# A change to a kernel

A Trainium2 kernel in raw Bass. Each change is traced through the code before it is run; then its result is given, and at the end why.

## The inputs

From the reference program:

~~~python
D_MODEL = 1024
BATCH = 1
SEQ = 256
DEPTH = 2
N_MIXERS = 2
N_A_LAYERS = (DEPTH + 1) // 2
N_B_LAYERS = DEPTH // 2
RMS_EPS = 1e-6
NEG_INF = -1e30
A_GROUPS = ((128, 1), (512, 4), (2048, 16))
A_N_GROUPS = len(A_GROUPS)
A_HEADS = 16
A_HEAD_DIM = D_MODEL // A_HEADS
A_WIDTH = A_HEADS * A_HEAD_DIM
A_IN_WIDTH = A_N_GROUPS * 3 * A_WIDTH
ROPE_THETA = 10000.0
B_HEADS = 4
B_KEY_DIM = D_MODEL // 2 // B_HEADS
B_VAL_DIM = D_MODEL // B_HEADS
B_QK_WIDTH = B_HEADS * B_KEY_DIM
B_V_WIDTH = B_HEADS * B_VAL_DIM
B_GATE_RANK = 16
B_GATE_TAU = 16.0
B_CHUNK = 64
B_IN_WIDTH = 2 * B_QK_WIDTH + 2 * B_V_WIDTH + 2 * B_GATE_RANK
FFN_HIDDEN = -(-8 * D_MODEL // (3 * 256)) * 256
DEPTH_2 = 1
CTX_LEN = 256
GRID_W = 64
ATTN_HEADS = 8
ATTN_KV_HEADS = 2
ATTN_GROUP = ATTN_HEADS // ATTN_KV_HEADS
HEAD_DIM = 128
ROPE_AXIS_DIM = HEAD_DIM // 2
Q_BLOCK = 128
GDN_HEADS = 8
GDN_DK = 128
GDN_DV = 128
GDN_CHUNK = 64
SHORT_CONV = 3
D_FF = 2816
FFN_CONV = 3
NORM_EPS = 1e-6
def setup_inputs(seed=0):
    out = dict(first_inputs(seed))
    for name, value in second_inputs(seed + 1).items():
        if name != "x":
            out[name + "_2"] = value
    return out
def setup_inputs(seed=0):
    import zlib
    import numpy as np
    out = dict(_drawn_inputs(seed))
    spreads = {}
    factors = {'a_q_norm': 8.0,
     'a_k_norm': 8.0,
     'b_gate_bias_f': 3.76,
     'b_gate_bias_b': 3.673,
     'b_out_norm': 15.504,
     'ctx_2': 19.087,
     'c_ctx_2': 10.196,
     'b_mod_2': 4.142,
     'q_norm_w_2': 200.0,
     'k_norm_w_2': 200.0,
     'a_log_2': 3.342,
     'gdn_norm_w_2': 41.039,
     'ffn_conv_b_2': 34.761}
    for name, (base, spread) in spreads.items():
        noise = np.random.default_rng([zlib.crc32(name.encode()), seed]).standard_normal(out[name].shape)
        drawn = base * np.exp(spread * noise) if base else spread * noise
        out[name] = jnp.asarray(drawn.astype(out[name].dtype))
    for name, factor in factors.items():
        out[name] = (out[name] * factor).astype(out[name].dtype)
    return out
~~~

## The kernel

This version passes the check below. Parts that the changes do not touch are left out, as marked.

~~~python
from contextlib import contextmanager
import concourse.bass as bass
from concourse import mybir
import numpy as np
F32 = mybir.dt.float32
F32R = mybir.dt.float32r
I32 = mybir.dt.int32
ALU = mybir.AluOpType
ACT = mybir.ActivationFunctionType
AX = mybir.AxisListType
P = 128
D = 1024
KT = D // P
SEQ = 256
TT = SEQ // P
EPS = 1e-6
CW = 512
HK = 4
A_GROUPS = ((128, 1), (512, 4), (2048, 16))
NG = len(A_GROUPS)
A_HEADS, A_HD = 16, 64
GLA_HEADS, GLA_DK, GLA_DV, GLA_RANK, GLA_TAU = 4, 128, 256, 16, 16.0
CHUNK = 64
NCH = SEQ // CHUNK
FF = 2816
FT = FF // P
N_FFC = FF // 256
NH2, KV2, HD2 = 8, 2, 128
# ... lines 29 to 36 stand in the diff
    c = {}
    c["ident"] = np.eye(P, dtype=f32)
    same = p[:, None] // CHUNK == p[None, :] // CHUNK
    c["gla_f"] = (same & (p[:, None] <= p[None, :])).astype(np.int32).view(f32)
    c["gla_b"] = (same & (p[:, None] > p[None, :])).astype(np.int32).view(f32)
    c["cum_f"] = (same & (p[:, None] <= p[None, :])).astype(f32)
    c["cum_b"] = (same & (p[:, None] >= p[None, :])).astype(f32)
    c["ones_bd"] = same.astype(f32)
    c["even"] = np.repeat((p[:, None] < CHUNK), P, 1).astype(f32)
    c["odd"] = np.repeat((p[:, None] >= CHUNK), P, 1).astype(f32)
    c["ones"] = np.ones((P, P), f32)
    c["neg_f"] = np.where(same & (p[:, None] <= p[None, :]), 0, -1e30).astype(f32)
    c["neg_b"] = np.where(same & (p[:, None] >= p[None, :]), 0, -1e30).astype(f32)
    for b in LEVELS:
        m = (p[:, None] // (2 * b) == p[None, :] // (2 * b)) & (p[:, None] // b != p[None, :] // b)
        c[f"level{b}"] = m.astype(f32)
    tok = np.arange(SEQ).reshape(TT, P).T.astype(f32)
    half = A_HD // 2
    inv = (10000.0 ** (-np.arange(half, dtype=f32) / half)).astype(f32)
# ... lines 56 to 59 left out
    both = []
    for ids in (tok // 64, tok % 64):
        a = (ids.astype(f32)[:, :, None] * inv).astype(f32)
        both.append((np.concatenate([np.cos(a)] * 2, -1), np.concatenate([-np.sin(a), np.sin(a)], -1)))
# ... lines 64 to 66 left out
def attention_masks():
    i, j = np.arange(SEQ)[:, None], np.arange(SEQ)[None, :]
    m = [np.where((abs(i - j) <= w // 2) & ((i - j) % d == 0), 0, -1e30) for w, d in A_GROUPS]
    m = np.stack(m, 1).astype(np.float32)
    return np.ascontiguousarray(m.reshape(TT, P, NG, SEQ).transpose(1, 0, 2, 3)).reshape(P, -1)
class Counter:
# ... lines 73 to 75 left out
    def inc(self, ins, by=1):
        ins.then_inc(self.sem, by)
        self.n += by
        return (self, self.n, self.var is not None)
    def now(self):
        return (self, self.n, self.var is not None)
    def back(self, k):
        return (self, max(self.n - k, 0), self.var is not None)
def w(eng, *marks):
    best = {}
    for m in marks:
        if m is not None and (m[0] not in best or best[m[0]][1] <= m[1]):
            best[m[0]] = m
    for c, v, moving in best.values():
        if moving and c.var is not None and c.per:
            eng.wait_ge(c.sem, c.var * c.per + v)
        elif v > 0:
            eng.wait_ge(c.sem, v)
def bc(ap, axis, n):
    ap = ap.unsqueeze(axis)
    shape = list(ap.shape)
    shape[axis] = n
    return ap.to_broadcast(shape)
def build(nc, ins, out, const_at, vec_at, row_at, stop=None):
    pe, act, dve, pool, sp = nc.tensor, nc.scalar, nc.vector, nc.gpsimd, nc.sync
    T, A, V, G = (Counter(nc, "s_" + n) for n in ("pe", "act", "dve", "pool"))
    raw_in = [Counter(nc, f"s_raw{i}") for i in range(2)]
    hi_ok = [Counter(nc, f"s_hi{i}") for i in range(2)]
    lo_ok = [Counter(nc, f"s_lo{i}") for i in range(2)]
    used = [Counter(nc, f"s_used{i}") for i in range(2)]
    L = Counter(nc, "s_small")
    stored = Counter(nc, "s_stored")
    counters = [T, A, V, G, *raw_in, *hi_ok, *lo_ok, *used]
    def w_apart(eng, *marks):
        w(eng, *marks)
        if eng is dve:
            dve.memset(unused[:, 0:1], 0.0)
        else:
            pool.tensor_tensor(unused[:, 2:3], unused[:, 1:2], unused[:, 1:2], ALU.add)
    @contextmanager
    def loop(n, chunks, **per):
        names = dict(pe=T, act=A, dve=V, pool=G)
        each = {c: 0 for c in counters}
        each.update({names[k]: v for k, v in per.items()})
        each.update({c: chunks for c in (*hi_ok, *lo_ok, *used)})
        each.update({c: 32 * chunks for c in raw_in})
        with nc.Fori(0, n) as i:
            for c in counters:
                c.var, c.per, c.top = i, each[c], c.n
            yield i
            made = {c.name: (c.n - c.top, c.per) for c in counters}
            assert all(a == b for a, b in made.values()), f"increments per iteration: {made}"
            for c in counters:
                c.n, c.var = c.top + n * c.per, None
    at = [nc.sbuf_base + (-nc.sbuf_base) % 64]
    def place(name, shape, dt=F32, offset=None):
        n = int(np.prod(shape[1:]))
        t = nc.alloc_sbuf_tensor_at(name, shape, dt, offset=at[0] if offset is None else offset)
        if offset is None:
            at[0] += 4 * n
        return t
    ps = nc.alloc_psum_tensor("ps", [P, 8, 512], F32)
    raw = place("raw", [P, 2, HK, CW])
# ... lines 139 to 147 left out
    unused, eps_col = small[:, 0:4], small[:, 4:5]
    xs = place("xs", [P, 4, KT, SEQ], F32R)
    arena_at = at[0]
    arena_n = (nc.sbuf_usable_end - arena_at) // 4 // 8 * 8
    hid = place("hid", [P, 2, FT, SEQ], F32R, offset=arena_at + 4 * (arena_n - 2 * FT * SEQ))
    XS = 4 * KT * SEQ
    wide = place("wide", [P, arena_n + XS], offset=arena_at - 4 * XS)
    print("arena", arena_n)
    class Carve:
        def __init__(self, start=0, end=arena_n):
            self.at, self.end = start, end
        def __call__(self, *shape):
            n = int(np.prod(shape))
            v = wide[:, XS + self.at:XS + self.at + n]
            self.at += n
            assert self.at <= self.end, (self.at, self.end)
            names = "abcdef"[:len(shape)]
            if len(shape) > 1:
                v = v.rearrange(f"p ({' '.join(names)}) -> p {' '.join(names)}", **dict(zip(names, shape)))
            return v
    def const(name):
        a, b = const_at[name]
        return cst[:, a:b]
# ... lines 171 to 173 left out
    def load_row(dst, name):
        a, b = row_at[name]
        L.inc(act.dma_start(dst, ins["rows"][a:b].partition_broadcast(P)), 16)
    ident = const("ident")
# ... lines 178 to 181 left out
    def request(source):
        if source is None:
            return
        for s in range(2):
            srcs, nk = source(s)
            w(sp, hi_ok[s].now(), lo_ok[s].now())
            for (k0, k1, c0, c1), src in srcs:
                raw_in[s].inc(sp.dma_start(raw[:, s, k0:k1, c0:c1], src), 16)
            w(act, raw_in[s].now(), used[s].now())
            hi_ok[s].inc(act.activation(whi[:, s, 0:nk, :], raw[:, s, 0:nk, :], ACT.Copy))
            w(dve, raw_in[s].now(), hi_ok[s].now())
            lo_ok[s].inc(dve.tensor_tensor(wlo[:, s, 0:nk, :], raw[:, s, 0:nk, :],
                                           whi[:, s, 0:nk, :].bitcast(F32), ALU.subtract))
    def cols(wmat, c0, k0=0, nks=(HK, HK)):
        def source(s):
            nk, kk = nks[s], k0 + (nks[0] if s else 0)
            h = nk // 2
            return [((j * h, (j + 1) * h, 0, CW),
                     wmat[(kk + j * h) * P:(kk + (j + 1) * h) * P, bass.ds(c0, CW)].rearrange("(k p) n -> p k n", p=P))
                    for j in range(2)], nk
        return source
    def gate_up(wmat, c):
        def source(s):
            return [((0, HK, 256 * j, 256 * (j + 1)),
                     wmat[s * HK * P:(s + 1) * HK * P, bass.ds(c * 256 + j * FF, 256)].rearrange("(k p) n -> p k n", p=P))
# ... lines 207 to 212 left out
    def chunk_tok(banks, tiles=(0, 1), width=CW):
        for s in range(2):
            w(pe, hi_ok[s].now(), lo_ok[s].now())
            for b, t in zip(banks, tiles):
# ... lines 217 to 223 left out
    def chunk_feat(banks, both=False):
        n = 2 * SEQ if both else SEQ
        for s in range(2):
            w(pe, hi_ok[s].now(), lo_ok[s].now())
            for mb, b in enumerate(banks):
                for k in range(HK):
# ... lines 230 to 234 left out
                    i_ = mm3(ps[:, b, 0:n], whi[:, s, k, mb * P:(mb + 1) * P],
                             wlo[:, s, k, mb * P:(mb + 1) * P], rh, rl,
# ... lines 237 to 239 left out
    def settle(*engs):
        for e in engs or (pe, act, dve, pool):
            w(e, T.now(), A.now(), V.now(), G.now(), used[0].now(), used[1].now())
    def rsqrt(dst, src):
        w(dve, A.inc(act.activation(dst, src, ACT.Sqrt, bias=eps_col)))
        return V.inc(dve.reciprocal(dst, dst))
# ... lines 246 to 251 left out
    def to_split(src, seq, stage, scale=None, shift=None):
        read = [None, None]
# ... lines 254 to 277 left out
    def norm_split(src, seq, c, scale, shift=None):
        st, sq, xn, stage = c(8), c(D), c(TT, D), c(2, 512)
# ... lines 280 to 374 left out
    def head_norm_rope(x, nh, hd, nt, cos, sin, dst, bufs, rope=True):
        sq, r, xn, a, b = bufs
# ... lines 377 to 410 left out
    def layer_a(nxt):
# ... lines 412 to 418 left out
        sq = c(1024)
# ... lines 420 to 432 left out
        def chunk(g, j, nxt_, ends):
            kind, half, gi = j // 2, j % 2, bass.ds(g, 1)
# ... lines 435 to 462 left out
        S, E, ET = (c(2, NG * SEQ) for _ in range(3))
# ... lines 464 to 471 left out
        scale = A_HD ** -0.5
        with loop(A_HEADS // 2, 0, pe=1 + 3 * 4, act=2 + 2 * 4, dve=1 + 5 * 4, pool=0) as hp:
# ... lines 474 to 496 left out
            def scores(u):
# ... lines 498 to 505 left out
                sc = ps[:, b:b + 2, :].rearrange("p a b -> p (a b)")[:, 0:NG * SEQ]
# ... lines 507 to 543 left out
    def layer_b(nxt):
# ... lines 545 to 569 left out
        for j in range(4):
            dst = (v, r)[j // 2]
# ... lines 572 to 597 left out
        bias = vcol("gla_bias").rearrange("p (d h) -> p d h", d=2)
# ... lines 599 to 605 left out
        A.inc(act.activation(t2, t2, ACT.Exp, scale=-1.0))
        w(act, A.now())
        A.inc(act.activation(t2, t2, ACT.Ln, bias=1.0))
# ... lines 609 to 635 left out
        act.activation(e2, t2, ACT.Exp, scale=-1.0)
        A.inc(act.activation(e3, e3, ACT.Exp))
        o = c(TT, VW)
        qd, kd, ke = c(2, SEQ), c(2, SEQ), c(2, SEQ)
        kt = [c(2, TT, P) for _ in range(2)]
        AT = c(TT, P)
        S = c(2, NCH, GLA_DV)
# ... lines 643 to 647 left out
        mf, mb = const("gla_f").bitcast(I32), const("gla_b").bitcast(I32)
        with loop(GLA_HEADS, 0, pe=4 + TT, act=1, dve=2 + 2 + 2 * (NCH - 1) + TT) as h:
# ... lines 650 to 652 left out
            for d in range(2):
                e = [x[:, d, hs] for x in (e1, e2, e3)]
                qh, kh = (x[:, bass.ds(h, 1), :].rearrange("p a n -> p (a n)") for x in (qT, kT_))
# ... lines 656 to 664 left out
            for q in range(2):
                rr = slice(64 * q, 64 * q + 64)
# ... lines 667 to 680 left out
            for d in range(2):
                for j in range(NCH - 1):
                    n = j if d == 0 else NCH - 1 - j
                    slot = ps[:, 2 + d * 2 + j // 2, (j % 2) * SEQ:(j % 2 + 1) * SEQ]
# ... lines 685 to 687 left out
                for j in range(NCH - 1):
                    n = j if d == 0 else NCH - 1 - j
                    to = n + 1 if d == 0 else n - 1
# ... lines 691 to 711 left out
        sq, st = e1.rearrange("p a b -> p (a b)"), dec.rearrange("p a b -> p (a b)")
# ... lines 713 to 727 left out
    def modulation(nxt):
# ... lines 729 to 731 left out
        bias, sil, wide_c, rows = c(6, D), c(2, KT), c(KT, SEQ), c(2, CW)
# ... lines 733 to 767 left out
    def attention_2(akv_next, o):
# ... lines 769 to 772 left out
        tk, tq = c(2, NT2, HD2), c(2, TT, HD2)
        gk, gq = c(HD2), c(HD2)
        sq = c(1024)
        bufs = (sq, c(16), c(1024), c(1024), sq)
        kT = c(KV2, NT2 * P)
        settle(act)
        load_row(gk, "k_norm")
        load_row(gq, "q_norm")
        cosv = const("cos_2").rearrange("p (t d) -> p t d", t=TT)
        sinv = const("sin_2").rearrange("p (t d) -> p t d", t=TT)
        settle(pool)
        w(pool, L.now())
        for tab, gain in ((tk, gk), (tq, gq)):
            for t in range(TT):
                pool.tensor_tensor(tab[:, 0, t, :], cosv[:, t, :], gain, ALU.mult)
                for s_ in range(4):
                    o_, i_ = slice(s_ * 32, s_ * 32 + 32), slice((s_ ^ 1) * 32, (s_ ^ 1) * 32 + 32)
                    pool.tensor_tensor(tab[:, 1, t, o_], sinv[:, t, o_], gain[:, i_], ALU.mult)
        for t in range(TT, NT2):
            pool.tensor_copy(tk[:, 0, t, :], gk)
        G.inc(pool.memset(tk[:, 1, TT:NT2, :], 0.0))
# ... lines 794 to 796 left out
        w(dve, m, G.now())
        head_norm_rope(ps[:, 0:4, 0:256], KV2, HD2, NT2, tk[:, 0], tk[:, 1],
                       lambda t: k[:, t, :].rearrange("p (h d) -> p h d", d=HD2), bufs)
        w(act, V.now())
        A.inc(act.activation(v, ps[:, 0:4, 256:512], ACT.Copy))
# ... lines 802 to 809 left out
        settle(pe)
        for g in range(KV2):
            for t in range(NT2):
                i_ = pe.transpose(ps[:, g, t * P:(t + 1) * P], k[:, t, g * HD2:(g + 1) * HD2], ident)
        w(dve, T.inc(i_))
        V.inc(dve.tensor_copy(kT, ps[:, 0:2, :]))
        c.at = 0 + NT2 * 512 + 2048
        stg, qT = c(TT, CW), c(TT, CW)
        E, ET = c(2, CW), c(2, CW)
        mx, ngm, l, rl = (c(8) for _ in range(4))
        assert c.at <= NT2 * 512 + 2048 + 1536 + 256 + 1024 * 3 + 16
        settle(act, dve)
        scale = HD2 ** -0.5
        with loop(KV2, 0, pe=1 + 8 * 3, act=1 + 8 * 1, dve=1 + 8 * 5) as g:
            gcols = bass.ds(g * CW, CW)
            w(act, T.now())
            A.inc(act.activation(stg, q[:, :, gcols], ACT.Copy))
            w(pe, A.now(), V.now())
            for t in range(TT):
                for h in range(GROUP2):
                    i_ = pe.transpose(ps[:, t, h * P:(h + 1) * P], stg[:, t, h * P:(h + 1) * P], ident)
# ... lines 831 to 833 left out
            def scores(u):
                h, t, par = u // 2, u % 2, u % 2
                w(pe, V.now() if u < 2 else state[u - 2]["exp"])
                i_ = pe.matmul(ps[:, 2 + par, :], qT[:, t, h * P:(h + 1) * P],
                               kT[:, bass.ds(g, 1), :].rearrange("p a n -> p (a n)"), start=True, stop=True)
                w(dve, T.inc(i_), A.now())
                V.inc(dve.tensor_reduce(mx[:, u:u + 1], ps[:, 2 + par, :], AX.X, ALU.max))
                w(dve, V.now())
                V.inc(dve.tensor_scalar(ngm[:, u:u + 1], mx[:, u:u + 1], -scale, None, ALU.mult))
                w(act, V.now(), T.now())
                state[u] = {"exp": A.inc(act.activation(E[:, par, :], ps[:, 2 + par, :], ACT.Exp, bias=ngm[:, u:u + 1],
                                                        scale=scale, accum_out=l[:, u:u + 1]))}
            def values(u):
                h, t, par = u // 2, u % 2, u % 2
                w(pe, state[u]["exp"], V.now() if u < 2 else state[u - 2]["out"])
                for j in range(NT2):
                    i_ = pe.transpose(ps[:, 4 + par, j * P:(j + 1) * P], E[:, par, j * P:(j + 1) * P], ident)
# ... lines 851 to 853 left out
                V.inc(dve.reciprocal(rl[:, u:u + 1], l[:, u:u + 1]))
                w(pe, m_)
                for j in range(NT2):
                    i_ = pe.matmul(ps[:, 6 + par, 0:P], ET[:, par, j * P:(j + 1) * P], v[:, j, bass.ds(g * HD2, HD2)],
                                   start=(j == 0), stop=(j == NT2 - 1))
                w(dve, T.inc(i_), V.now())
                state[u]["out"] = V.inc(dve.tensor_scalar(o[:, t, bass.ds(g * CW + h * P, P)], ps[:, 6 + par, 0:P],
# ... lines 861 to 866 left out
    def gdn_inputs(qkv, nxt):
        w_in, c0 = ins["w_in_2"][0], 512
        settle()
        c = Carve(start=24 * 512, end=arena_n - 2048)
        y, z = c(4, 2, SEQ), c(4, 2, SEQ)
        taps_all = vcol("gdn_conv").rearrange("p (b t) -> p b t", t=3)
        def one(ci, par, after, ends):
# ... lines 874 to 876 left out
            request(after)
            taps = ccur[:, par, 0:12].rearrange("p (b t) -> p b t", t=3)
            w(pool, V.now(), A.now())
            G.inc(pool.tensor_copy(taps, taps_all[:, bass.ds(ci * 4, 4), :]))
            xq = ps[:, b0:b0 + 4, :].rearrange("p b (s n) -> p b s n", s=2)
            w(act, m, G.now(), V.now(), A.now())
            for q in range(4):
                i_ = act.activation(y[:, q], xq[:, q], ACT.Copy, scale=taps[:, q, 1:2])
            w(dve, A.inc(i_), V.now())
            for q in range(4):
                dve.scalar_tensor_tensor(z[:, q, :, 1:SEQ], xq[:, q, :, 0:SEQ - 1], taps[:, q, 0:1], y[:, q, :, 1:SEQ],
                                         ALU.mult, ALU.add)
            V.inc(dve.tensor_copy(z[:, :, :, 0:1], y[:, :, :, 0:1]))
            w(dve, V.now())
            for q in range(4):
                dve.scalar_tensor_tensor(y[:, q, :, 0:SEQ - 1], xq[:, q, :, 1:SEQ], taps[:, q, 2:3],
                                         z[:, q, :, 0:SEQ - 1], ALU.mult, ALU.add)
            V.inc(dve.tensor_copy(y[:, :, :, SEQ - 1:SEQ], z[:, :, :, SEQ - 1:SEQ]))
            w(act, V.now())
            A.inc(act.activation(qkv[:, bass.ds(ci * 4, 4), :], y.rearrange("p b s n -> p b (s n)"), ACT.Silu))
        with loop(2, 2, act=4, dve=4, pool=2) as i:
            for par in range(2):
                ends = (V.back(2), A.back(2))
# ... lines 900 to 909 stand in the diff
        load_row(dt, "dt_bias")
        settle(pe, dve)
        w(pe, L.now())
        w(dve, L.now())
        for k in range(KT):
            pe.matmul(ps[0:32, 0, :], wz[:, k, :], xs[:, 0:4:2, k, :].bitcast(F32), start=(k == 0), stop=False)
# ... lines 916 to 929 stand in the diff
        A.inc(act.activation(t2, t1, ACT.Abs))
        w(act, A.now())
        A.inc(act.activation(t2, t2, ACT.Exp, scale=-1.0))
        act.activation(a_log, a_log, ACT.Exp)
        w(act, A.now())
        A.inc(act.activation(t2, t2, ACT.Ln, bias=1.0))
        w(dve, A.now())
        V.inc(dve.scalar_tensor_tensor(t1, t1, 0.0, t2, ALU.max, ALU.add))
        w(dve, V.now())
        V.inc(dve.scalar_tensor_tensor(la, t1, -1.0, bc(a_log, 1, NT2), ALU.mult, ALU.mult))
        w(pe, V.now())
        flat = la.rearrange("p t n -> p (t n)")
        for j, name in enumerate(("cum_f", "cum_b", "ones_bd", "even", "odd")):
            i_ = pe.matmul(ps[:, 2 + j, 0:64], const(name), flat, start=True, stop=True)
        m = T.inc(i_)
# ... lines 945 to 951 stand in the diff
        w(act, V.now())
        act.activation(kinds[:, 2], kinds[:, 0], ACT.Exp)
        act.activation(kinds[:, 3], t1, ACT.Exp)
# ... lines 955 to 1143 stand in the diff
        ctx = Carve(start=8192)(TT, D)
        w(act, V.now())
        L.inc(act.dma_start(ctx, ins["ctx_2"][0].rearrange("(t p) d -> p t d", p=P)), 16)
        w(act, L.now())
        w(dve, L.now())
        norm_split(ctx, 1, Carve(), modcol[:, 1, :, 1], modcol[:, 0, :, 1])
        norm_split(resid, 0, Carve(), modcol[:, 1, :, 0], modcol[:, 0, :, 0])
        attn = Carve(start=arena_n - 2048)(TT, D)
        attention_2(cols(w_in, 512), attn)
        if stop == 10:
            return attn
        Z0 = 4640
        c = Carve()
# ... lines 1157 to 1164 stand in the diff
        if stop == 12:
            return gdn
        settle()
        c = Carve()
        z, gt = c(TT, D), c(TT, 2 * D)
        y = c(TT, D)
        sq = c(TT * D)
        st = c(16)
        gain = c(GDN_D)
        stage = c(2, 512)
        assert c.at <= 24 * CW
        load_row(gain, "gdn_norm")
        reads = [A.now()] * 4
        for j in range(6):
# ... lines 1179 to 1183 left out
            dst = z[:, :, j * CW:(j + 1) * CW] if j < 2 else gt[:, :, (j - 2) * CW:(j - 1) * CW]
            A.inc(act.activation(dst, ps[:, b0:b0 + 2, :], ACT.Silu if j < 2 else ACT.Sigmoid))
            reads.append(A.now())
        nh = TT * GDN_HEADS
        A.inc(act.activation(sq, gdn.rearrange("p t n -> p (t n)"), ACT.Square, scale=GDN_D ** -0.5))
        w(dve, A.now())
        V.inc(dve.tensor_reduce(st[:, 0:nh], sq.rearrange("p (n d) -> p n d", d=GDN_D), AX.X, ALU.add))
        w(act, V.now())
        w(dve, rsqrt(st[:, 0:nh], st[:, 0:nh]), L.now())
        o3 = gdn.rearrange("p t (h d) -> p (t h) d", d=GDN_D)
        V.inc(dve.tensor_tensor(o3, o3, bc(st[:, 0:nh], 2, GDN_D), ALU.mult))
        w(dve, V.now())
        V.inc(dve.tensor_tensor(o3, o3, bc(gain, 1, nh), ALU.mult))
        w(dve, V.now())
        V.inc(dve.tensor_tensor(gdn, gdn, z, ALU.mult))
        settle()
        to_split(lambda t, k: attn[:, t, k * P:(k + 1) * P], 0, stage)
        settle()
        to_split(lambda t, k: gdn[:, t, k * P:(k + 1) * P], 1, stage)
        after = [cols(ins["w_pa_2"][0], CW), cols(ins["w_pd_2"][0], 0), cols(ins["w_pd_2"][0], CW), cols(ins["w_out_2"][0], 0)]
        prod = sq.rearrange("p (t n) -> p t n", t=TT)
        for j in range(4):
# ... lines 1206 to 1208 left out
            request(after[j])
# ... lines 1210 to 1213 left out
            else:
# ... lines 1215 to 1217 left out
                V.inc(dve.tensor_tensor(yo, yo, pr, ALU.add))
        settle()
# ... lines 1220 to 1225 left out
    V.inc(dve.memset(unused[:, :], 0.0))
    V.inc(dve.memset(eps_col, EPS))
# ... lines 1228 to 1232 left out
    def finish(src):
        settle(sp)
        stored.inc(sp.dma_start(out[0].rearrange("(t p) d -> p t d", p=P), src), 16)
        w(sp, stored.now())
    first_gu = [gate_up(ins["ffn_w_gate_up"][i], 0) for i in range(2)]
    norm_split(resid, 0, Carve(), a_norm[:, 0, :])
    layer_a(first_gu[0])
    if stop == 0: return finish(resid[:, :, :])
    norm_split(resid, 0, Carve(), f_norm[:, 0, :])
    ffn(ins["ffn_w_gate_up"][0], ins["ffn_w_down"][0], cols(ins["b_w_in"][0], 0))
    if stop == 1: return finish(resid[:, :, :])
    norm_split(resid, 0, Carve(), a_norm[:, 1, :])
    layer_b(first_gu[1])
    if stop == 2: return finish(resid[:, :, :])
    norm_split(resid, 0, Carve(), f_norm[:, 1, :])
# ... lines 1248 to 1251 left out
    if got is not None:
        return finish(got)
    norm_split(resid, 0, Carve(), modcol[:, 3, :, 0], modcol[:, 2, :, 0])
# ... lines 1255 to 1257 left out
    settle()
    c = Carve()
    st, sq, o, gain = c(8), c(D), c(TT, D), c(D)
    load_row(gain, "final_norm")
    rstd_of(resid, TT, D, st, sq)
    w(dve, V.now(), L.now())
    for t in range(TT):
        V.inc(dve.scalar_tensor_tensor(o[:, t, :], resid[:, t, :], st[:, t:t + 1], gain, ALU.mult, ALU.mult))
    finish(o)
def pack(parts):
    at, n = {}, 0
    for name, a in parts:
        at[name] = (n, n + a.shape[-1])
        n += a.shape[-1]
    return np.ascontiguousarray(np.concatenate([a for _, a in parts], -1)), at
# ... lines 1273 to 1278 left out
def kernel(**inputs):
    import concourse.bacc as bacc
    from concourse.bass_utils import run_bass_kernel_spmd
# ... lines 1282 to 1296 left out
    arrays.update(consts=consts, vecs=vecs, rows=rows, a_mask=attention_masks())
    nc = bacc.Bacc("TRN2", target_bir_lowering=False, num_devices=1)
    ins = {n: nc.dram_tensor(f"in_{n}", a.shape, F32, kind="ExternalInput").ap() for n, a in arrays.items()}
# ... lines 1300 to 1304 left out
~~~

## The check

Each version is built for the chip and then run in the instruction-level simulator with its race detector on. The run must end, and the outputs must be finite and agree with the reference within bounds. A version can fail by a data race, a semaphore race, a deadlock, NaN or inf, wrong values, a read of memory that it has not written, or a refusal by the build. The simulator fills memory that was never written with NaN and refuses most reads of bytes that still belong to an earlier tile.

## Change 1, to the kernel above

~~~diff
--- before.py
+++ after.py
@@ -29,8 +29,9 @@
 GROUP2 = NH2 // KV2
 GDN_HEADS, GDN_D = 8, 128
 NT2 = 4
+NK = 10
 LEVELS = (1, 2, 4, 8, 16, 32)
-GDN_PER = dict(pe=80, act=41, dve=50, pool=6)
+GDN_PER = dict(pe=80, act=43, dve=50, pool=7)
 def constants():
     p = np.arange(P)
     f32 = np.float32
@@ -900,10 +901,11 @@
                 one(i * 2 + par, par, cols(w_in, c0 + (i * 2 + par + 1) * CW), ends)
         for ci in (4, 5):
             one(ci, ci % 2, cols(w_in, c0 + (ci + 1) * CW) if ci == 4 else nxt, (V.back(2), A.back(2)))
-    def gdn_scalars(sc, c):
+    def gdn_scalars(qkv, sc, c):
         wz, zf = c(KT, 32), c(512)
         a_log, dt = c(16), c(16)
         la, t1, t2 = c(NT2, 16), c(NT2, 16), c(NT2, 16)
+        sq, rn = c(4, CW), c(NT2, 2, GDN_HEADS)
         settle(act)
         L.inc(act.dma_start(wz, ins["w_in_2"][0][:, 3584:3616].rearrange("(k p) n -> p k n", p=P)), 16)
         load_row(a_log, "a_log")
@@ -916,14 +918,29 @@
             i_ = pe.matmul(ps[0:32, 0, :], wz[:, k, :], xs[:, 1:4:2, k, :].bitcast(F32), start=False, stop=(k == KT - 1))
         w(dve, T.inc(i_))
         V.inc(dve.tensor_copy(zf[0:32, :], ps[0:32, 0, :]))
-        w(pe, V.now())
+        lens = ps[:, 7, 0:64].rearrange("p (t a h) -> p t a h", t=NT2, a=2)
+        read = T.now()
+        for g in range(4):
+            w(act, read)
+            sq_ok = A.inc(act.activation(sq, qkv[:, 4 * g:4 * g + 4, :], ACT.Square))
+            w(pe, sq_ok)
+            for j in range(4):
+                for t in range(NT2):
+                    i_ = pe.matmul(lens[:, t, g // 2, 4 * (g % 2) + j:4 * (g % 2) + j + 1], sq[:, j, t * P:(t + 1) * P],
+                                   const("ones")[:, 0:1], start=True, stop=True)
+            read = T.inc(i_)
+        w(act, read)
+        A.inc(act.activation(rn, lens, ACT.Sqrt, bias=eps_col))
+        w(dve, A.now())
+        rn_ok = V.inc(dve.reciprocal(rn, rn))
+        w(pe, rn_ok)
         for t in range(NT2):
             i_ = pe.transpose(ps[:, 1, 32 * t:32 * t + 32], zf[0:32, t * P:(t + 1) * P], ident[0:32, 0:32])
         m = T.inc(i_)
         z = ps[:, 1, 0:128].rearrange("p (t n) -> p t n", t=NT2)
         kinds = sc.rearrange("p k t d h -> p k t (d h)")
         w(act, m)
-        A.inc(act.activation(kinds[:, 1], z[:, :, 0:16], ACT.Sigmoid))
+        A.inc(act.activation(kinds[:, 9], z[:, :, 0:16], ACT.Sigmoid))
         w(dve, A.now())
         V.inc(dve.tensor_tensor(t1, z[:, :, 16:32], bc(dt, 1, NT2), ALU.add))
         w(act, V.now())
@@ -945,7 +962,9 @@
         w(dve, m)
         res = [ps[:, 2 + j, 0:64].rearrange("p (t d h) -> p t d h", t=NT2, d=2) for j in range(5)]
         for d in range(2):
-            i_ = dve.tensor_copy(sc[:, 0, :, d, :], res[d][:, :, d, :])
+            dve.tensor_copy(sc[:, 0, :, d, :], res[d][:, :, d, :])
+            dve.tensor_copy(sc[:, 7, :, d, :], rn[:, :, 1, :])
+            i_ = dve.tensor_scalar(sc[:, 8, :, d, :], rn[:, :, 0, :], GDN_D ** -0.5, None, ALU.mult)
         V.inc(i_)
         w(dve, V.now())
         V.inc(dve.tensor_tensor(t1, ps[:, 4, 0:64].rearrange("p (t n) -> p t n", t=NT2), kinds[:, 0], ALU.subtract))
@@ -955,189 +974,272 @@
         for q in range(2):
             i_ = act.activation(kinds[:, 5 + q], ps[:, 5 + q, 0:64].rearrange("p (t n) -> p t n", t=NT2), ACT.Exp)
         w(dve, A.inc(i_))
+        V.inc(dve.tensor_tensor(kinds[:, 1], kinds[:, 9], kinds[:, 7], ALU.mult))
+        w(dve, V.now())
+        dve.tensor_tensor(kinds[:, 3], kinds[:, 3], kinds[:, 7], ALU.mult)
         V.inc(dve.scalar_tensor_tensor(kinds[:, 4], kinds[:, 1], -1.0, kinds[:, 2], ALU.mult, ALU.mult))
+        w(dve, V.now())
+        V.inc(dve.tensor_tensor(kinds[:, 2], kinds[:, 2], kinds[:, 8], ALU.mult))
     def gdn_heads(qkv, sc, o, lo, hi):
-        c = lo
         NM = NT2 * 2
-        hc = c(7, NT2 * 2)
-        kn, qn, vs = c(CW), c(SEQ), c(CW)
-        PT = c(2, TT, P)
-        NTm, XT = c(2, NT2, P), c(2, NT2, P)
-        X, Y = c(2, NT2, P), c(2, NT2, P)
-        big = c(2 * NM * P)
-        c = hi
-        S = c(2, 6, P)
-        PD = c(TT, P)
+        hn = lo(NK, NT2 * 2)
+        PTn, NTm, XT, X, Y = lo(2, TT, P), lo(2, NT2, P), lo(2, NT2, P), lo(2, NT2, P), lo(2, NT2, P)
+        BT = [lo(2, NT2, P) for _ in range(2)]
+        Ig, Ib = BT
         decT = Y
-        Ig, Ib = (big[:, j * NM * P:(j + 1) * NM * P].rearrange("p (d t n) -> p d t n", d=2, t=NT2) for j in range(2))
-        BT = (Ig, Ib)
-        flatx = X.rearrange("p d t n -> p (d t n)")
-        sqq = flatx[:, 0:768]
-        rr = S.rearrange("p d t n -> p (d t n)")[:, 0:768]
-        R, dl = X, Y
-        kd = (Ig, Ib)
-        h4 = hc.rearrange("p k (t d) -> p k d t", d=2)
+        hc = lo(NK, NT2 * 2)
+        R, PT, PD, S, qst, dl = hi(2, NT2, P), hi(2, TT, P), hi(TT, P), hi(2, 4, P), hi(SEQ), lo(2, NT2, P)
+        kn = hi(CW)
+        Sc = hi(2, 2, P)
+        half = [raw[:, q].rearrange("p a b -> p (a b)") for q in range(2)]
+        four = "p (d t n) -> p d t n"
+        kd = [half[q][:, 0:NM * P].rearrange(four, d=2, t=NT2) for q in range(2)]
+        XTr = half[0][:, NM * P:].rearrange(four, d=2, t=NT2)
+        kst, vst = half[1][:, NM * P:NM * P + CW], half[1][:, NM * P + CW:]
+        rowed = lambda a: a.rearrange("p k (t d) -> p k d t", d=2)
         chunks = {0: [(1, 0, 0), (1, 0, 1), (1, 1, 0), (1, 1, 1), (0, 0, 0), (0, 0, 1), (0, 1, 0), (0, 1, 1)]}
         chunks[1] = chunks[0][3::-1] + chunks[0][:3:-1]
         settle()
+        for e in (act, dve):
+            w(e, hi_ok[0].now(), hi_ok[1].now(), lo_ok[0].now(), lo_ok[1].now())
         negs = (const("neg_f"), const("neg_b"))
-        nlev = len(LEVELS) - 1
-        with loop(GDN_HEADS, 0, **GDN_PER) as h:
-            blk = lambda j: qkv[:, bass.ds(h + 8 * j, 1), :].rearrange("p a n -> p (a n)")
-            settle(act, dve, pe, pool)
-            V.inc(dve.tensor_copy(hc, sc.rearrange("p k t d h -> p k (t d) h")[:, :, :, bass.ds(h, 1)].rearrange("p k n a -> p k (n a)")))
-            act.activation(sqq[:, 0:512], blk(1), ACT.Square)
-            A.inc(act.activation(sqq[:, 512:768], blk(0)[:, 0:SEQ], ACT.Square))
-            ma = A.now()
-            A.inc(act.activation(vs, blk(2), ACT.Copy))
-            w_apart(pool, V.now())
+        lev = [const(f"level{b}") for b in LEVELS]
+        for q in range(2):
+            i_ = dve.memset(kd[q][64 - 64 * q:128 - 64 * q], 0.0)
+        V.inc(i_)
+        hd = rowed(hn)
+        hr = rowed(hc)
+        def block(h, j):
+            return qkv[:, bass.ds(h + 8 * j, 1) if not isinstance(h, int) else slice(h + 8 * j, h + 8 * j + 1), :].rearrange("p a n -> p (a n)")
+        def column(h):
+            c_ = bass.ds(h, 1) if not isinstance(h, int) else slice(h, h + 1)
+            return sc.rearrange("p k t d h -> p k (t d) h")[:, :, :, c_].rearrange("p k n a -> p k (n a)")
+        def prepare(h, ready):
+            w(dve, *ready["hn free"])
+            v0 = V.inc(dve.tensor_copy(hn, column(h)))
+            w_apart(pool, v0, ready["BT free"])
+            w(act, v0, ready["BT free"])
+            mk = A.inc(act.activation(kn, block(h, 1), ACT.Copy))
             for d in range(2):
                 for t in range(NT2):
-                    pool.tensor_scalar(Ig[:, d, t, :], ident, h4[:, 0, d, t:t + 1], None, ALU.mult)
-                    i_ = pool.tensor_scalar(Ib[:, d, t, :], ident, h4[:, 1, d, t:t + 1], None, ALU.mult)
-            mg = G.inc(i_)
-            w(pe, ma)
-            pe.matmul(ps[:, 0, :], const("ones"), sqq[:, 0:512], start=True, stop=True)
-            mt = T.inc(pe.matmul(ps[:, 1, 0:SEQ], const("ones"), sqq[:, 512:768], start=True, stop=True))
-            w(act, mt)
-            w(dve, rsqrt(rr, ps[:, 0:2, :].rearrange("p a b -> p (a b)")[:, 0:768]))
-            dve.tensor_tensor(kn, blk(1), rr[:, 0:512], ALU.mult)
-            V.inc(dve.scalar_tensor_tensor(qn, blk(0)[:, 0:SEQ], GDN_D ** -0.5, rr[:, 512:768], ALU.mult, ALU.mult))
-            w(pe, mg)
-            for d in range(2):
-                pe.matmul(ps[:, 2 + d, :], const("ones_bd"), Ig[:, d].rearrange("p t n -> p (t n)"), start=True, stop=True)
-                i_ = pe.matmul(ps[:, 4 + d, :], const("ones_bd"), Ib[:, d].rearrange("p t n -> p (t n)"), start=True, stop=True)
-            mt = T.inc(i_)
-            w(pe, V.now())
-            for t in range(NT2):
-                pe.matmul(ps[:, 6, t * P:(t + 1) * P], kn[:, t * P:(t + 1) * P], kn[:, t * P:(t + 1) * P], start=True, stop=True)
-            for t in range(TT):
-                i_ = pe.matmul(ps[:, 7, t * P:(t + 1) * P], kn[:, t * P:(t + 1) * P], qn[:, t * P:(t + 1) * P], start=True, stop=True)
-            mk = T.inc(i_)
-            w(dve, mt)
+                    if t < 2:
+                        ig = pool.tensor_scalar(Ig[:, d, t, :], ident, hd[:, 0, d, t:t + 1], None, ALU.mult)
+                    else:
+                        ia = act.activation(Ig[:, d, t, :], ident, ACT.Copy, scale=hd[:, 0, d, t:t + 1])
+            mg = (G.inc(ig), A.inc(ia))
             for d in range(2):
                 for t in range(NT2):
-                    i_ = dve.scalar_tensor_tensor(decT[:, d, t, :], ps[:, 2 + d, t * P:(t + 1) * P], h4[:, 0, d, t:t + 1],
+                    if t < 1:
+                        ig = pool.tensor_scalar(Ib[:, d, t, :], ident, hd[:, 1, d, t:t + 1], None, ALU.mult)
+                    else:
+                        ia = act.activation(Ib[:, d, t, :], ident, ACT.Copy, scale=hd[:, 1, d, t:t + 1])
+            mi = (G.inc(ig), A.inc(ia))
+            kh, qh = kn, block(h, 0)
+            w(pe, ready["banks free"], mk)
+            for t in range(NT2):
+                pe.matmul(ps[:, 4, t * P:(t + 1) * P], kh[:, t * P:(t + 1) * P], kh[:, t * P:(t + 1) * P], start=True, stop=True)
+            for t in range(TT):
+                i_ = pe.matmul(ps[:, 5, t * P:(t + 1) * P], kh[:, t * P:(t + 1) * P], qh[:, t * P:(t + 1) * P], start=True, stop=True)
+            mk = T.inc(i_)
+            yield
+            yield
+            w(pe, *mg)
+            for d in range(2):
+                i_ = pe.matmul(ps[:, d, :], const("ones_bd"), Ig[:, d].rearrange("p t n -> p (t n)"), start=True, stop=True)
+            mr = T.inc(i_)
+            yield
+            w(pe, *mi)
+            for d in range(2):
+                i_ = pe.matmul(ps[:, 2 + d, :], const("ones_bd"), Ib[:, d].rearrange("p t n -> p (t n)"), start=True, stop=True)
+            mb = T.inc(i_)
+            yield
+            w(dve, mr)
+            for d in range(2):
+                for t in range(NT2):
+                    i_ = dve.scalar_tensor_tensor(decT[:, d, t, :], ps[:, d, t * P:(t + 1) * P], hd[:, 0, d, t:t + 1],
                                                   negs[d], ALU.subtract, ALU.add)
-            w(act, V.inc(i_))
-            A.inc(act.activation(decT, decT, ACT.Exp))
-            w(dve, A.now(), mk)
+                md = V.inc(i_)
+                w(act, md)
+                me = A.inc(act.activation(decT[:, d], decT[:, d], ACT.Exp))
+                yield
             for d in range(2):
-                dve.tensor_tensor(PT[:, d], decT[:, d, 0:TT, :], ps[:, 7, 0:SEQ].rearrange("p (t n) -> p t n", t=TT), ALU.mult)
-                i_ = dve.tensor_tensor(NTm[:, d], decT[:, d], ps[:, 6, :].rearrange("p (t n) -> p t n", t=NT2), ALU.mult)
-            V.inc(i_)
-            w(dve, V.now())
+                w(dve, me, mk)
+                for t in range(NT2):
+                    kq = ps[:, 5, t * P:(t + 1) * P]
+                    if t < TT:
+                        dve.scalar_tensor_tensor(PTn[:, d, t], kq, hd[:, 7, d, t:t + 1], decT[:, d, t], ALU.mult, ALU.mult)
+                    i_ = dve.scalar_tensor_tensor(NTm[:, d, t], ps[:, 4, t * P:(t + 1) * P], hd[:, 7, d, t:t + 1],
+                                                  decT[:, d, t], ALU.mult, ALU.mult)
+                mn = ready["mn"] = V.inc(i_)
+                yield
+            w(dve, mn, mb)
             for d in range(2):
-                i_ = dve.tensor_tensor(NTm[:, d], NTm[:, d], ps[:, 4 + d, :].rearrange("p (t n) -> p t n", t=NT2), ALU.mult)
-            V.inc(i_)
-            lev = [const(f"level{b}") for b in LEVELS]
-            w(dve, V.now(), T.now())
-            V.inc(dve.tensor_tensor(BT[1], NTm, lev0_bc(lev[0]), ALU.mult))
-            w(dve, V.now())
-            V.inc(dve.tensor_tensor(XT, id_bc(ident), BT[1], ALU.subtract))
+                i_ = dve.tensor_tensor(NTm[:, d], NTm[:, d], ps[:, 2 + d, :].rearrange("p (t n) -> p t n", t=NT2), ALU.mult)
+            mn = V.inc(i_)
+            yield
             bt_ok = {}
-            def level_part(j):
-                w(pool, V.now(), T.now(), G.now())
+            def level_part(j, free):
+                w(pool, mn, free)
                 bt_ok[j] = G.inc(pool.tensor_tensor(BT[(j - 1) % 2], NTm, lev0_bc(lev[j]), ALU.mult))
-            level_part(1)
-            xt_ok = [V.now(), V.now()]
-            for j in range(1, nlev + 1):
+            w(dve, mn, mb)
+            v1 = V.inc(dve.tensor_tensor(XT, NTm, lev0_bc(lev[0]), ALU.mult))
+            level_part(1, mb)
+            w(dve, v1)
+            v1 = V.inc(dve.tensor_tensor(XT, lev0_bc(ident), XT, ALU.subtract))
+            level_part(2, mb)
+            yield
+            xt_ok = [v1, v1]
+            for j in range(1, len(LEVELS)):
                 bt = BT[(j - 1) % 2]
-                x_ok = [None, None]
+                x_ok, y_ok = [None, None], [None, None]
                 for d in range(2):
                     w(pe, xt_ok[d])
                     for t in range(NT2):
                         i_ = pe.transpose(ps[:, d, t * P:(t + 1) * P], XT[:, d, t, :], ident)
                     w(act, T.inc(i_))
                     x_ok[d] = A.inc(act.activation(X[:, d].rearrange("p t n -> p (t n)"), ps[:, d, :], ACT.Copy))
-                y_ok = [None, None]
+                    yield
                 for d in range(2):
                     w(pe, x_ok[d], bt_ok[j])
                     for t in range(NT2):
                         i_ = pe.matmul(ps[:, 2 + d, t * P:(t + 1) * P], bt[:, d, t, :], X[:, d, t, :], start=True, stop=True)
-                    w(act, T.inc(i_))
+                    mt = T.inc(i_)
+                    w(act, mt)
                     y_ok[d] = A.inc(act.activation(Y[:, d].rearrange("p t n -> p (t n)"), ps[:, 2 + d, :], ACT.Copy))
-                if j < nlev:
-                    level_part(j + 1)
+                    yield
+                if j + 2 < len(LEVELS):
+                    level_part(j + 2, mt)
+                if j + 1 == len(LEVELS):
+                    w(dve, ready["rec"])
                 for d in range(2):
                     w(pe, y_ok[d])
                     for t in range(NT2):
                         i_ = pe.matmul(ps[:, 4 + d, t * P:(t + 1) * P], Y[:, d, t, :], XT[:, d, t, :], start=True, stop=True)
                     w(dve, T.inc(i_))
-                    xt_ok[d] = V.inc(dve.tensor_tensor(XT[:, d].rearrange("p t n -> p (t n)"), XT[:, d].rearrange("p t n -> p (t n)"),
+                    to = XT if j + 1 < len(LEVELS) else XTr
+                    xt_ok[d] = V.inc(dve.tensor_tensor(to[:, d].rearrange("p t n -> p (t n)"), XT[:, d].rearrange("p t n -> p (t n)"),
                                                        ps[:, 4 + d, :], ALU.subtract))
-            w(pe, A.now(), V.now())
+                    yield
+            ready["XTr"] = xt_ok[1]
+            ready["BT free"] = mt
+            ready["banks free"] = xt_ok[1]
+        def operands(h, ready):
+            w(act, ready["out"])
+            act.activation(kst, block(h, 1), ACT.Copy)
+            act.activation(qst, block(h, 0)[:, 0:SEQ], ACT.Copy)
+            ma = A.inc(act.activation(vst, block(h, 2), ACT.Copy))
+            w(dve, ready["out"], ready["mn"])
+            dve.tensor_copy(PT, PTn)
+            mc = V.inc(dve.tensor_copy(hc, hn))
+            ready["hn free"] = (mc,)
+            w(pe, ma, mc)
             for t in range(NT2):
-                pe.transpose(ps[:, 6, t * P:(t + 1) * P], kn[:, t * P:(t + 1) * P], ident)
-                i_ = pe.transpose(ps[:, 7, t * P:(t + 1) * P], vs[:, t * P:(t + 1) * P], ident)
-            mt = T.inc(i_)
-            w(dve, V.now(), mt)
-            for q in range(2):
-                i_ = dve.memset(kd[q][64 - 64 * q:128 - 64 * q], 0.0)
-            V.inc(i_)
+                pe.transpose(ps[:, 6, t * P:(t + 1) * P], kst[:, t * P:(t + 1) * P], ident)
+                i_ = pe.transpose(ps[:, 7, t * P:(t + 1) * P], vst[:, t * P:(t + 1) * P], ident)
+            yield
+            w(dve, T.inc(i_), mc)
             for d in range(2):
                 for q in range(2):
                     rw = slice(64 * q, 64 * q + 64)
-                    dve.tensor_tensor(kd[q][rw, d], ps[rw, 6, :].rearrange("p (t n) -> p t n", t=NT2), bc(h4[rw, 3, d, :], 2, P), ALU.mult)
-                i_ = dve.tensor_tensor(R[:, d], ps[:, 7, :].rearrange("p (t n) -> p t n", t=NT2), bc(h4[:, 1, d, :], 2, P), ALU.mult)
-            V.inc(i_)
-            s_ok = [V.now(), V.now()]
+                    dve.tensor_tensor(kd[q][rw, d], ps[rw, 6, :].rearrange("p (t n) -> p t n", t=NT2), bc(hr[rw, 3, d, :], 2, P), ALU.mult)
+                i_ = dve.tensor_tensor(R[:, d], ps[:, 7, :].rearrange("p (t n) -> p t n", t=NT2), bc(hr[:, 9, d, :], 2, P), ALU.mult)
+            ready["R"] = V.inc(i_)
+            yield
+        def state_at(d, n):
+            return S[:, d, n, :] if n < 4 else Sc[:, d, n - 4, :]
+        def recur(h, ready):
+            s_ok = [ready["R"]] * 2
+            r_ok = [ready["R"]] * 2
             slot = [None, None]
+            d_ok = [None, None]
             for st in range(8):
+                where = []
                 for d in range(2):
                     seq, tl, q = chunks[d][st]
                     t = 2 * seq + tl
-                    rw = slice(64 * q, 64 * q + 64)
                     nx = (5, 4, 5, None, None, None, None, None)[st]
-                    xi = lambda s_: 2 * chunks[d][s_][1] + chunks[d][s_][2]
-                    if st >= 3:
-                        nx = xi(st + 1) if st < 7 else None
-                    b = 2 * d
-                    if st:
+                    if 3 <= st < 7:
+                        nx = 2 * chunks[d][st + 1][1] + chunks[d][st + 1][2]
+                    where.append((t, q, slice(64 * q, 64 * q + 64), nx))
+                if st:
+                    for d in range(2):
+                        t, q, rw, nx = where[d]
                         w(pe, s_ok[d])
-                        i_ = pe.matmul(ps[:, b, 0:P], kn[:, t * P:(t + 1) * P], S[:, d, slot[d], :], start=True, stop=True)
-                        w(dve, T.inc(i_), V.now())
-                        V.inc(dve.scalar_tensor_tensor(R[rw, d, t, :], ps[rw, b, 0:P], h4[rw, 4, d, t:t + 1], R[rw, d, t, :],
-                                                       ALU.mult, ALU.add))
-                    w(pe, V.now())
-                    i_ = pe.matmul(ps[:, b + 1, 0:P], XT[:, d, t, :], R[:, d, t, :], start=True, stop=True)
+                        i_ = pe.matmul(ps[:, 6 + d, 0:P], kst[:, t * P:(t + 1) * P], state_at(d, slot[d]), start=True, stop=True)
+                        w(dve, T.inc(i_), r_ok[d])
+                        r_ok[d] = V.inc(dve.scalar_tensor_tensor(R[rw, d, t, :], ps[rw, 6 + d, 0:P], hr[rw, 4, d, t:t + 1],
+                                                                 R[rw, d, t, :], ALU.mult, ALU.add))
+                    yield
+                for d in range(2):
+                    t, q, rw, nx = where[d]
+                    w(pe, r_ok[d], ready["XTr"])
+                    i_ = pe.matmul(ps[:, 6 + d, P:2 * P], XTr[:, d, t, :], R[:, d, t, :], start=True, stop=True)
                     w(act, T.inc(i_))
-                    A.inc(act.activation(dl[:, d, t, :], ps[:, b + 1, 0:P], ACT.Copy))
-                    if nx is not None:
-                        w(pe, A.now())
-                        i_ = pe.matmul(ps[:, 4 + d, 0:P], kd[q][:, d, t, :], dl[:, d, t, :], start=True, stop=True)
-                        w(dve, T.inc(i_), V.now())
+                    d_ok[d] = A.inc(act.activation(dl[:, d, t, :], ps[:, 6 + d, P:2 * P], ACT.Copy))
+                yield
+                if st < 7:
+                    for d in range(2):
+                        t, q, rw, nx = where[d]
+                        w(pe, d_ok[d])
+                        i_ = pe.matmul(ps[:, 6 + d, 2 * P:3 * P], kd[q][:, d, t, :], dl[:, d, t, :], start=True, stop=True)
+                        w(dve, T.inc(i_), s_ok[d])
                         if st == 0:
-                            V.inc(dve.tensor_copy(S[:, d, nx, :], ps[:, 4 + d, 0:P]))
+                            s_ok[d] = V.inc(dve.tensor_copy(state_at(d, nx), ps[:, 6 + d, 2 * P:3 * P]))
                         else:
-                            V.inc(dve.scalar_tensor_tensor(S[:, d, nx, :], S[:, d, slot[d], :], h4[:, 5 + q, d, t:t + 1],
-                                                           ps[:, 4 + d, 0:P], ALU.mult, ALU.add))
+                            s_ok[d] = V.inc(dve.scalar_tensor_tensor(state_at(d, nx), state_at(d, slot[d]), hr[:, 5 + q, d, t:t + 1],
+                                                                     ps[:, 6 + d, 2 * P:3 * P], ALU.mult, ALU.add))
                         slot[d] = nx
-                        s_ok[d] = V.now()
-            w(pe, V.now(), A.now())
+                    yield
+            w(pe, d_ok[0], d_ok[1], s_ok[0], s_ok[1])
             for t in range(TT):
                 for d in range(2):
                     i_ = pe.matmul(ps[:, 6, t * P:(t + 1) * P], PT[:, d, t, :], dl[:, d, t, :], start=(d == 0), stop=(d == 1))
-            mt = T.inc(i_)
-            w(act, mt)
-            A.inc(act.activation(PD.rearrange("p t n -> p (t n)"), ps[:, 6, 0:SEQ], ACT.Copy))
+            w(act, T.inc(i_))
+            for t in range(TT):
+                i_ = act.activation(PD[:, t], ps[:, 6, t * P:(t + 1) * P], ACT.Copy, scale=hr[:, 8, 0, t:t + 1])
+            ma = A.inc(i_)
+            yield
             for d in range(2):
                 for t in range(TT):
                     for q in range(2):
                         i_ = pe.matmul(ps[64 * q:64 * q + 64, 7, (2 * d + t) * P:(2 * d + t + 1) * P],
-                                       qn[:, (2 * t + q) * CHUNK:(2 * t + q + 1) * CHUNK], S[:, d, 2 * t + q, :], start=True, stop=True)
-            w(dve, T.inc(i_), A.now())
+                                       qst[:, (2 * t + q) * CHUNK:(2 * t + q + 1) * CHUNK], S[:, d, 2 * t + q, :], start=True, stop=True)
+            mt = T.inc(i_)
+            yield
+            w(dve, mt, ma)
             for d in range(2):
                 if d:
-                    w(dve, V.now())
+                    w(dve, md)
                 for t in range(TT):
-                    dst = PD[:, t, :] if d == 0 else o[:, t, bass.ds(h * P, P)]
-                    i_ = dve.scalar_tensor_tensor(dst, ps[:, 7, (2 * d + t) * P:(2 * d + t + 1) * P], h4[:, 2, d, t:t + 1],
+                    c_ = bass.ds(h * P, P) if not isinstance(h, int) else slice(h * P, h * P + P)
+                    dst = PD[:, t, :] if d == 0 else o[:, t, c_]
+                    i_ = dve.scalar_tensor_tensor(dst, ps[:, 7, (2 * d + t) * P:(2 * d + t + 1) * P], hr[:, 2, d, t:t + 1],
                                                   PD[:, t, :], ALU.mult, ALU.add)
-                V.inc(i_)
+                md = V.inc(i_)
+            ready["out"] = md
+            ready["rec"] = md
+            yield
+        def braid(a, b):
+            a, b = iter(a), iter(b)
+            while any([next(x, "end") is None for x in (a, b)]):
+                pass
+        def after(first, second):
+            yield from first
+            yield from second
+        def done():
+            return {"hn free": (V.now(), A.now(), G.now()), "BT free": T.now(), "banks free": V.now(), "rec": V.now(),
+                    "out": V.now(), "mn": V.now(), "R": V.now(), "XTr": V.now()}
+        ready = done()
+        for _ in after(prepare(0, ready), operands(0, ready)):
+            pass
+        with loop(GDN_HEADS - 1, 0, **GDN_PER) as h:
+            ready = done()
+            braid(prepare(h + 1, ready), after(recur(h, ready), operands(h + 1, ready)))
+        for _ in recur(GDN_HEADS - 1, done()):
+            pass
+        settle(sp)
     def lev0_bc(m):
         return bc(bc(m, 1, NT2), 1, 2)
-    id_bc = lev0_bc
     def layer_c(nxt):
         w_in = ins["w_in_2"][0]
         settle()
@@ -1157,8 +1259,8 @@
         qkv = c(24, CW)
         gdn_inputs(qkv, cols(w_in, Z0))
         gdn = c(TT, D)
-        sc = c(7, NT2, 2, GDN_HEADS)
-        gdn_scalars(sc, Carve(start=c.at, end=arena_n - 2048))
+        sc = c(NK, NT2, 2, GDN_HEADS)
+        gdn_scalars(qkv, sc, Carve(start=c.at, end=arena_n - 2048))
         if stop == 11:
             return attn
         gdn_heads(qkv, sc, gdn, Carve(c.at, arena_n - 2048), Carve(-XS // 2, 0))
~~~

### Trace

1. Hunks in order.
- `NK = 10`; `GDN_PER` becomes pe=80, act=43, dve=50, pool=7.
- `gdn_scalars` gains `qkv`, `sq` and `rn`, and forms squared lengths in bank 7 through `lens`.
- Sigmoid moves to kind 9. Kinds 7 and 8 hold the inverse lengths, and kinds 1 to 4 absorb them.
- `gdn_heads` is split into generators `prepare` (banks 0-5), `operands` and `recur` (banks 6-7), braided so head h+1 is prepared while head h recurs. `raw` holds `kd`, `XTr`, `kst` and `vst`. The per-iteration `settle` goes.
- `layer_c`: `sc` grows from 7 to 10 kinds.

2. Do the counts match? `prepare`:
- PE: `mk`, `mr`, `mb` and 5 levels × 6 = 33.
- ACT: `mk`, two `ia`, two `me`, 5×4 = 25.
- DVE: 1+2+2+1+2+10 = 18.
- Pool: 2, levels 1 and 2, then j=1,2,3 give three more = 7.

`operands` adds PE 1, ACT 1, DVE 2. `recur` adds PE 14+16+14+2 = 46, ACT 16+1 = 17, DVE 14+14+2 = 30. The sums are 80, 43, 50 and 7, so the assert holds.

3. Space. `hi` is 4096 words (XS//2): R 1024, PT 512, PD 256, S 1024, qst 256, kn 512, Sc 512 = 4096, and `self.at <= self.end` accepts equality. `lo` takes 80+512+4×1024+2048+80+1024 = 7840, against 7992 before. `sc` grows 192 words, so the end moves 40 words. `arena_n` depends on omitted lines, so that total cannot be formed. The added `gdn_scalars` buffers end well below the end of `lo`.

4. Are the lengths right and ordered? `lens[:, t, g // 2, 4 * (g % 2) + j]`: g=0, j=0 is q head 0; g=1, j=3 is q head 7; g=2 and g=3 are k. `sq` as stationary with a ones column gives one value per token on its partition. `w(act, read)` guards the reuse of `sq`, and `w(pe, sq_ok)` guards its read. ACT reads bank 7 after `read`; the next PE writing waits `rn_ok`, which also covers the `zf` copy. DVE's later read of `rn` follows `w(dve, V.now())` before `la`. Each column is a single overwriting matmul, so the bank-wide bit clear that the Trainium skill's PSUM page describes costs nothing. Closed.

5. Are all ten kinds written, and is the algebra the same? 0 and 5-6 as before; 7 and 8 in the d loop; 9 by Sigmoid; 1 = 9×7; 3 multiplied by 7; 4 from 1 and the unscaled 2; then, after `w(dve, V.now())`, 2 multiplied by 8. NTm gets rk on rows from kind 7 and beta·rk on columns through `Ib` from kind 1. PTn gets rk on rows, and rq arrives by `scale=hr[:, 8, 0, t:t + 1]` on output tokens. R starts as v·beta (kind 9), kind 4 carries -beta·rk·exp against raw `kst`, and kind 2 carries rq. The same function results.

6. Can `raw` still be wanted? The last `request` filled it with the Z0 chunk. ACT and DVE wait `hi_ok` and `lo_ok` for both slots before touching it, so both conversions are finished. The half-row split is 0:1024 `kd[q]`, then `XTr` in half 0 and `kst`, `vst` (512 each) in half 1. The memsets cover rows 64:128 for q=0 and 0:64 for q=1, the complements of `rw`. The final `settle(sp)` orders the next DMA into `raw`. Closed.

7. Do the braid's marks exist when read? `prepare` has ten yields before the levels and six per level; its `w(dve, ready["rec"])` at j=5 runs in round 39. `recur` has 3×8 yields, then three more, so `ready["rec"]` and `ready["out"]` are set in round 27. `operands` starts in round 28, when `ready["mn"]` (rounds 7-8) is the new head's mark. So `XTr` is rewritten only after the old head's output, and `PT`, `hc`, `kst`, `qst` and `vst` only after `ready["out"]`, which follows every PE reader through `mt`.

8. Does the removed `settle` leave a gap at the iteration start? `hn` waits V, A and G from `done()`. `Ig`, `Ib` and `kn` wait `v0` and T, covering PE's old reads. Bank 4 waits `banks free` = V.now(). `recur` starts on `R` = V.now(); `kst` and `qst` reached PE through `ma`. `dl` is no longer an alias of `Y`, so the levels cannot overwrite it. DVE's first `decT` write waits `mr`, behind PE's last use of `Y`. NTm's old Pool readers fall under G.

9. Are `BT` slots recycled safely? Level 1 uses BT[0] (`Ig`) and level 2 BT[1] (`Ib`), both after `mb`, which completes behind `mr` because matmuls complete in order. At j=1, `level_part(3, mt)` writes BT[0] after both d matmuls read it; j=3 writes level 5 likewise. PE waits `bt_ok[j]` each time.

10. Bank collisions? The Trainium skill's PSUM page names same bank and quadrant on two engines as the error. In `prepare`, PE rewrites banks 0-1 after `xt_ok` and earlier `x_ok`; banks 2-3 after `y_ok` of the previous level; banks 4-5 after `xt_ok` of the same d. In `recur`, bank 6+d is written by PE, read by DVE (`r_ok`), written, read by ACT (`d_ok`), written, read by DVE (`s_ok`), each waited. The end waits both d's. `operands` transposes into 6 and 7 wait `mc`, after `out`. The two halves share no bank.

11. States: st 0,1,2 go to Sc slots 1,0,1; st 3-6 go to S[0..3] for d=0 and S[3..0] for d=1; the output reads S[0..3]. In-place R updates wait T and `r_ok`. Every mark waited on is already issued in program order, so no cycle forms. Pool touches no PSUM, and each new DVE op has at most one PSUM tensor input.

12. Nothing found fails. The riskiest access is DVE's write of `XTr` in `raw` while the previous head may still read it; `w(dve, ready["rec"])` in round 39, after round 27 set it, closes that. The unseen arena size is the residual doubt, at 40 words. The forecast is a pass.

Verdict before the run: it passes the check (chance of passing: 86 in 100).

### Result

The version failed with a data race.

~~~text
PsumBankConflict: PSUM bank conflict (core 0): DVE READ(ps) and the earlier PE WRITE(ps) both use PSUM bank 4, partitions 0-31, and nothing orders them: the earlier instruction is PE instruction #6541 and engine DVE is only synchronized with PE instructions through #6537.
Prior Instruction I-10231 :  PE Matmult out=[dt.float32@ps_set+2432:[[4096, 128], [1, 128]]] in=[dt.float32@wide_61_set+25168:[[33472, 128], [1, 128]], dt.float32@wide_61_set+27216:[[33472, 128], [1, 128]]] start_tensor_calc=True stop_tensor_calc=True tile_size=(128, 128) tile_position=(0, 0)  update:S[s_pe]++1
Current Instruction I-10235 : DVE TensorTensor wait:S[s_pe]>=R[DVE_tmp_10232] out=[dt.float32@wide_61_set+24784:[[33472, 128], [1, 512]]] in=[dt.float32@wide_61_set+24784:[[33472, 128], [1, 512]], dt.float32@ps_set+2048:[[4096, 128], [1, 512]]] op=AluOpType.subtract  update:S[s_dve]++1
~~~

## Trying a fix

DVE's `XT` subtract reads bank 4 (`ps+2048`) while PE #6541, the t=3 product of that group, is not covered; DVE is ordered only through #6537, four matmuls back. `T.inc` numbers marks when Python calls it. The change put a `yield` in `operands` between the last transpose and `T.inc(i_)`. `recur` yields 7+8+7+3 = 25 times, since two yields stand inside `if st:` and `if st < 7:`. The transposes are emitted in round 26. In round 27 `prepare` takes the next number for its level-3 bank-4 product, then `operands` numbers the transpose, which comes earlier on PE. The product's wait is one short. Where the other stream can call `inc` on the same counter in between, each increment must be numbered before the generator yields; taking it in `operands` cures it at its source. The other printed generator increments already are.

~~~diff
--- before.py
+++ after.py
@@ -1137,6 +1137,7 @@
                 pe.transpose(ps[:, 6, t * P:(t + 1) * P], kst[:, t * P:(t + 1) * P], ident)
                 i_ = pe.transpose(ps[:, 7, t * P:(t + 1) * P], vst[:, t * P:(t + 1) * P], ident)
+            mt = T.inc(i_)
             yield
-            w(dve, T.inc(i_), mc)
+            w(dve, mt, mc)
             for d in range(2):
                 for q in range(2):
~~~

The transpose now gets its number before `prepare` resumes, so numbers follow PE program order and the level-3 product's mark counts its own increment. `mt` is local to `operands`, and PE still makes 80 increments per iteration; no space or instruction is added. The bank, `raw` and slot reuse recounted with the shorter `recur` stays ordered, as `rec` is set in round 25, before round 39. What remains is a later fault or wrong values that this early stop hid. Chance of passing: 86 in 100.

The patched version passed the check.

The run confirms that taking the transpose's number before the `yield` clears the reported conflict, and that no later fault stops this check; the patched version was not run on a chip. The patch cures the fault: the same instructions and waits are issued, in the same order on every engine, and only the numbering changes. It gives up no overlap and no part of the change, and the printed code shows no second place to mend.

## Why change 1 failed

A counted wait is met by whichever increments reach the semaphore first, so marks on one counter have to be numbered in the order in which the engine issues their instructions. This follows from `Counter.inc`, which numbers at the call. Before the change, `mt = T.inc(i_)` stood directly behind the matching transposes, with no generator to run in between.

A chip would be harmed: the wait is truly one increment short. The Trainium skill's PSUM page says that TensorE and VectorE on one bank and quadrant at once raise an error and can return wrong data, and a stale read is also possible.

The trace in hindsight. Step 11 stopped short: "Every mark waited on is already issued in program order". That rules out a deadlock, but it does not show that the waited value is raised by the instruction it was counted for. The trace took counting order for issue order. Step 2 summed the increments correctly, but the assert compares only totals, and a swap keeps them.

Step 10 looked at banks 4-5 from one side only. PE's rewrites do follow `xt_ok`, a DVE mark that is counted as it is issued, but the step never tested which PE instruction meets DVE's wait before its read of bank 4. Its "each waited" is about `recur`'s banks 6 and 7, and holds.

Step 7 also miscounted: "3×8 yields" should be 22, so `ready["out"]` is set in round 25 and `operands` starts in round 26. Its claims about `rec` and `mn` survive, but its rounds would have paired the late count with the j=4 transposes instead of the bank 4 matmuls. The patched version keeps these rounds and passes. Step 12 repeats the false round 27 for `rec`, though the order that it draws from it holds.

To carry over. When generators are interleaved over one counted semaphore, check that no other stream can call `inc` on that counter between issuing an instruction and calling `inc` on it. A `yield` there is harmful when another stream does so: its mark takes the lower number while the older instruction raises the semaphore first.
